# A change to a kernel

A Trainium2 kernel in raw Bass. Each change is traced through the code before it is run; then its result is given, and at the end why.

## The inputs

From the reference program:

~~~python
D_MODEL = 1024
BATCH = 1
SEQ = 256
DEPTH = 2
N_META = 16
N_MIXERS = 2
RMS_EPS = 1e-6
MLA_HEADS = 8
QK_NOPE = 128
QK_ROPE = 64
V_HEAD = 128
Q_LORA = 384
KV_LORA = 256
MLA_WIDTH = MLA_HEADS * V_HEAD
ROPE_BASE = 10000.0
Q_BLOCK = 128
MASK_VALUE = -1e30
LRU_WIDTH = 1024
LRU_BLOCKS = 4
LRU_BLOCK = LRU_WIDTH // LRU_BLOCKS
CONV_WIDTH = 4
LRU_C = 8.0
N_HEADS = 8
HEAD_DIM = 128
N_KV_HEADS = 2
ROPE_FRACTION_DIV = 4
ROPE_THETA = 500000.0
IDX_HEADS = 8
IDX_DIM = 64
TOPK_MAX = 256
CONF_WIDTH = D_MODEL
CONF_KERNEL = 31
SC_WIDTH = D_MODEL
SC_KERNEL = 3
FFN_DIM = 2816
FFN_KERNEL = 3
N_BRANCH = 3
NORM_EPS = 1e-6
Q_COLS = N_HEADS * HEAD_DIM
KV_COLS = N_KV_HEADS * HEAD_DIM
IQ_COLS = IDX_HEADS * IDX_DIM
IK_COLS = IDX_DIM
IW_COLS = IDX_HEADS
A_COLS = 2 * CONF_WIDTH
C_COLS = 3 * SC_WIDTH
G_COLS = N_BRANCH * D_MODEL
_IN_SIZES = (Q_COLS, KV_COLS, KV_COLS, IQ_COLS, IK_COLS, IW_COLS, A_COLS, C_COLS, G_COLS)
N_IN = sum(_IN_SIZES)
DEPTH_3 = 1
RET_HEADS = 4
def setup_inputs(seed=0):
    out = dict(first_inputs(seed))
    for name, value in second_inputs(seed + 1).items():
        if name != "x":
            out[name + "_2"] = value
    for name, value in third_inputs(seed + 2).items():
        if name != "x":
            out[name + "_3"] = value
    return out
def setup_inputs(seed=0):
    import zlib
    import numpy as np
    out = dict(_drawn_inputs(seed))
    spreads = {}
    factors = {'a_norm_g': 6.054,
     'a_q_norm_g': 8.0,
     'a_kv_norm_g': 8.0,
     'b_norm_g': 4.168,
     'b_b_rg': 8.0,
     'b_b_ig': 7.77,
     'q_norm_g_2': 5.581,
     'k_norm_g_2': 5.243,
     'conf_conv_b_2': 4.467,
     'conf_ln_b_2': 8.0,
     'ffn_conv_b_2': 4.617,
     'norm1_w_3': 6.365,
     'q_norm_w_3': 8.0,
     'k_norm_w_3': 8.0,
     'norm2_w_3': 5.666}
    for name, (base, spread) in spreads.items():
        noise = np.random.default_rng([zlib.crc32(name.encode()), seed]).standard_normal(out[name].shape)
        drawn = base * np.exp(spread * noise) if base else spread * noise
        out[name] = __import__('jax').numpy.asarray(drawn.astype(out[name].dtype))
    for name, factor in factors.items():
        out[name] = (out[name] * factor).astype(out[name].dtype)
    return out
~~~

## The kernel

This version passes the check below. Parts that the changes do not touch are left out, as marked.

~~~python
from collections import defaultdict
from contextlib import ExitStack, contextmanager
import numpy as np
import concourse.bass as bass
from concourse import mybir
F32 = mybir.dt.float32
ACT = mybir.ActivationFunctionType
ALU = mybir.AluOpType
AX = mybir.AxisListType
P = 128
D = 1024
ND = D // P
S = 256
# ... lines 14 to 22 left out
CK = 31
TOPK = min(256, S // 4)
def columns(w, cols, nk0=0, nk=None):
# ... lines 26 to 36 left out
def stream_plan():
    out = []
    def add(stage, weight, layer=0, **kw):
        out.append((stage, weight, layer, kw))
    def pl(stage, weight, layer, its, per, nk, cols_of, part=None):
        add(stage, weight, layer, its=its, n=per, size=nk * len(cols_of(0, 0)),
            part=part or (lambda w, it, q: columns(w, cols_of(it, q))))
    seq = lambda base: (lambda it, q: span(base + 512 * it + 256 * q))
    two = lambda a, b: (lambda it, q: span((a, b)[q] + 256 * it))
    def fast(stage, weight, layer, its, per, col):
        add(stage, weight, layer, its=its, n=per, size=2048, part=lambda w, it, q: evens(w, col(it, q)))
# ... lines 48 to 57 left out
    pl("A.v", "a_w_ukv", 0, 1, 1, 2,
       lambda it, q: np.concatenate([256 * h + 128 + span(0, 128) for h in range(8)]))
    pl("A.out", "a_w_out", 0, 2, 2, 8, seq(0))
    pl("B.u0", "b_w_in", 0, 1, 2, 8, seq(0))
    pl("B.u", "b_w_in", 0, 1, 2, 8, seq(512))
    pl("B.g0", "b_w_in", 0, 1, 1, 8, seq(1024))
    add("B.rg", "b_w_rg+b_w_ig", 0, its=1, n=2, size=2048,
        part=lambda w, it, q: np.concatenate([np.concatenate(
            [v[2 * q + c].reshape(2, P, 256).transpose(1, 0, 2) for v in w], 2) for c in range(2)], 1))
    pl("B.g1", "b_w_in", 0, 1, 3, 8, seq(1280))
    pl("B.out", "b_w_out", 0, 2, 2, 8, seq(0))
    for l in range(2):
        n = f"L{l}."
        qo, ko, vo, iqo, iko, ao, co, go = 0, 1024, 1280, 1536, 2048, 2120, 4168, 7240
        pl(n + "a0", "w_in_2", l, 1, 2, 8, two(ao, ao + 1024))
        fast(n + "a", "w_in_2", l, 3, 2, lambda it, q: ao + 256 + 1024 * q + 256 * it)
        fast(n + "q", "w_in_2", l, 4, 1, lambda it, q: qo + 256 * it)
        fast(n + "k", "w_in_2", l, 1, 1, lambda it, q: ko)
        fast(n + "v", "w_in_2", l, 1, 1, lambda it, q: vo)
# ... lines 77 to 83 stand in the diff
        fast(n + "sc", "w_sc_out_2", l, 4, 1, lambda it, q: 256 * it)
        pl(n + "attn0", "w_attn_out_2", l, 1, 1, 8, seq(0))
        fast(n + "attn", "w_attn_out_2", l, 3, 1, lambda it, q: 256 * it + 256)
        pl(n + "o0", "w_o_2", l, 1, 1, 8, seq(0))
        fast(n + "o", "w_o_2", l, 3, 1, lambda it, q: 256 * it + 256)
        pl(n + "up0", "w_up_2", l, 1, 2, 8, two(0, FFN))
        add(n + "up", "w_up_2", l, its=10, n=2, size=2048,
            part=lambda w, it, q: evens(w, FFN * q + 256 * it + 256))
        add(n + "down", "w_down_2", l, its=4, n=3, size=None, part=down_quarters)
    pl("C.mqk0", "w_in_3", 0, 1, 2, 8, seq(3072))
    fast("C.mqk", "w_in_3", 0, 2, 1, lambda it, q: 3584 + 256 * it)
    fast("C.mv", "w_in_3", 0, 2, 1, lambda it, q: 4096 + 256 * it)
    fast("C.rqk", "w_in_3", 0, 4, 1, lambda it, q: 256 * it)
    fast("C.rv", "w_in_3", 0, 4, 1, lambda it, q: 1024 + 256 * it)
    fast("C.rg", "w_in_3", 0, 4, 1, lambda it, q: 2048 + 256 * it)
    fast("C.gate", "w_in_3", 0, 8, 1, lambda it, q: 4608 + 256 * it)
    pl("C.moba", "w_moba_out_3", 0, 1, 2, 4, lambda it, q: span(512 * q, 512))
    pl("C.ret0", "w_ret_out_3", 0, 1, 1, 8, seq(0))
    fast("C.ret", "w_ret_out_3", 0, 3, 1, lambda it, q: 256 * it + 256)
    pl("C.o0", "w_o_3", 0, 1, 1, 8, seq(0))
    fast("C.o", "w_o_3", 0, 3, 1, lambda it, q: 256 * it + 256)
    add("C.up0", "w_ffn_gate_3+w_ffn_up_3", 0, its=1, n=2, size=2048,
        part=lambda w, it, q: columns(w[q], span(0)))
    add("C.up", "w_ffn_gate_3+w_ffn_up_3", 0, its=10, n=2, size=2048,
        part=lambda w, it, q: evens(w[q], 256 * it + 256))
    add("C.down", "w_ffn_down_3", 0, its=3, n=3, size=None, part=down_quarters)
    add("C.down3", "w_ffn_down_3", 0, its=1, n=3, size=None, part=lambda w, it, q: down_part(w, 1, 3 + q))
    return out
DOWN_K = (8, 8, 6)
def down_part(w, it, q):
    k0 = sum(DOWN_K[:q % 3])
    return columns(w, span(512 * it + 256 * (q // 3)), k0, DOWN_K[q % 3])
# ... lines 116 to 122 stand in the diff
    for stage, _, _, kw in plan:
        for it in range(kw["its"]):
            for q in range(kw["n"]):
                slot = sum(used) % 2
                used[slot] += 1
                order[stage, it, q] = (slot, used[slot])
    return order
# ... lines 130 to 143 left out
    at = 0
# ... lines 145 to 149 left out
def pack_params(inputs):
    cols = []
# ... lines 152 to 170 left out
def rope_table(T, dim, rot, base, reps):
# ... lines 172 to 178 left out
    swap = np.zeros((dim, dim), np.float32)
# ... lines 180 to 182 left out
        swap[i, i] = 1
    return np.tile(c, (reps, 1)), np.tile(s, (reps, 1)), np.kron(np.eye(reps, dtype=np.float32), swap)
CONST = {}
def constants():
    parts, at = [], 0
# ... lines 188 to 195 left out
    one, at_row = np.zeros((2, P, 32)), np.arange(P)
# ... lines 197 to 233 left out
class Engine:
# ... lines 235 to 238 left out
    def value(self, sem, n, back=0):
        if self.loop is None:
            return n
        per = self.counts.turns.get((self.name, self.loop[0]), {}).get(sem, 0)
        return n if per == 0 else self.loop[1] * per + n
    def done(self, sem, event=None):
        self.count[sem] += 1
        if event is not None:
            turns = self.loop[2] if self.loop else 1
            per = self.counts.turns.get((self.name, self.loop[0]), {}).get(sem, 0) if self.loop else 0
            self.counts.events[event] = (sem, self.count[sem], per, turns, self.loop[0] if self.loop else None)
        return self.sems[sem], 1
    def step(self, event=None):
        return self.done(self.name + "_step", event)
    def at(self, event):
        sem, n, per, turns, loop = self.counts.event(event)
        if self.loop and loop == self.loop[0]:
            return self.sems[sem], (n if per == 0 else self.loop[1] * per + n)
        return self.sems[sem], n + per * (turns - 1)
# ... lines 258 to 264 left out
    def last(self, before=0):
# ... lines 266 to 280 left out
    def frees(self, key, event=None):
# ... lines 282 to 297 left out
        before = self.value(what, self.count[what])
# ... lines 299 to 302 left out
        self.before = before
# ... lines 304 to 315 left out
def write_program(nc, wstream, params, consts, tokens, out, counts):
# ... lines 317 to 319 left out
    with ExitStack() as ctx:
# ... lines 321 to 329 left out
        xn = sb("xn", [P, ND, TA])
# ... lines 331 to 341 left out
        at = [0]
# ... lines 343 to 348 left out
        def C(name, rows=slice(0, P)):
            a, n = CONST[name]
            return cst[rows, a:a + n]
# ... lines 352 to 357 left out
        iq_halves, q_halves, k_halves = sem("iq_halves"), sem("q_halves"), sem("k_halves")
# ... lines 359 to 363 left out
        up = area(8, TA + 3)
# ... lines 365 to 373 left out
        at[0] = in_b
        uc, tr, ti, aa, ty, hs, yb = (area(8, TA) for _ in range(7))
        xg_b = hs
        at[0] = 0
        cp, ac = area(8, S + CK - 1), area(8, S)
        sg = area(24, S)
        qk0, qk = area(10, S), area(10, S)
        v2 = area(2, 2 * P)
        iq0, iq, ik0, ik = area(4, S), area(4, S), area(1, S), area(1, S)
        scp = area(8, S + 2)
        ys, mg, ya = area(8, S), area(8, S), area(8, S)
# ... lines 385 to 389 left out
        sel = area(2, S)
# ... lines 391 to 402 left out
        at[0] = 0
# ... lines 404 to 423 left out
        sums_at = {("C", part): sum_up_c for part in ("x", "retn", "up")}
        sums_at["C", "mg"] = sums_of(flat(ro))
        for L in ("L0", "L1"):
            sums_at.update({(L, "yc"): sums_of(flat(ac)), (L, "ys"): sums_of(flat(xn[:, :, :])[:, 0:16 * P])})
            sums_at.update({(L, "x"): sum_x_l, (L, "ya"): sum_ya_l, (L, "mg"): sum_mg_l, (L, "up"): sum_up_l})
        for r, ks in enumerate(DOWN_PAIRS):
            for L, where in (("L0", sum_down_l), ("L1", sum_down_l), ("C", sum_down_c)):
                sums_at[L, "down", r] = where[:, :, ks[0]:ks[-1] + 1]
        fast_blocks = [(*stage.split("."), it, q) for stage, _, _, kw in plan if stage in FAST
                       for it in range(kw["its"]) for q in range(kw["n"])]
        def sums_at_k(sums, which, k):
            return sums_at[sums][:, which, k]
        def pairs_of(block):
            return len(DOWN_PAIRS[block[3]]) if block[1] == "down" else 4
        def slot_of(block):
            return order[f"{block[0]}.{block[1]}", block[2], block[3]][0]
        def home_of(block):
# ... lines 441 to 447 stand in the diff
            same = [b for b in fast_blocks[:fast_blocks.index(block)] if home_of(b) == home_of(block)]
            return same[-1] if same else None
        block = ctx.enter_context(nc.Block())
        TILES = {S: ((0, P), (P, P)), TA: ((0, P), (P, P), (2 * P, META))}
        QT = [(0, 128, 128), (128, 128, 256), (256, 16, TA)]
        down_rows = [(0, 8), (8, 8), (16, 6)]
        LN_G, LN_B = "conf_ln_g_2", "conf_ln_b_2"
        def inverse(key, T=S):
            return tmp[:, {"NKV": 0, "NQ": 2, "N3": 2}.get(key, 1), 0:T]
        def causal_heads(e, pe, mm, L, heads, q, k, v, block_of, beside=None, pair=False, ends=True):
# ... lines 458 to 460 left out
            def logits(h):
                for event in ([("C.mqk0", h // 2), (L + "mqkn", h // 4)] if pair else
                              [(L + "rotated", "q"), (L + "rotated", "k")]):
# ... lines 464 to 543 left out
        def _(pe):
# ... lines 545 to 550 left out
            def halves(stage, q, nk, widths, rhs, T, first=True, last=True, held=None, ready=None,
                       token_major=False, between=None, late=0, split=None):
                slot = e.next_block()
                pe.wait_ge(*e.landed(slot))
                total = sum(widths)
                w = ring[:, slot, 0:nk * total].rearrange("p (k c) -> p k c", c=total)
                banks = held or []
                seen, ended = set(), {}
                def multiply(t, off, ks):
                    for k in ks:
                        if ready and k not in seen:
                            turn = isinstance(ready[k][0], tuple)
                            pe.wait_ge(*(e.at_turn(*ready[k]) if turn else e.at(ready[k])))
                        seen.add(k)
                        if token_major:
                            ended[t] = mm(banks[t], slice(0, P), slice(0, total), rhs(k)[:, P * t:P * t + P], w[:, k, :],
                                          start=k == 0, stop=k == nk - 1)
                        else:
                            ended[t] = mm(banks[t], slice(0, widths[t]), slice(0, T), w[:, k, off:off + widths[t]],
                                          rhs(k), start=first and k == 0, stop=last and k == nk - 1)
                def finish(t):
                    done = f"slot_done{slot}" if t == len(widths) - 1 else "main_done"
                    ended[t].then_inc(*e.done(done, ("pe", (stage, q, t)) if last else None))
                    if between and t == 0:
                        between()
                split = split or [(range(nk - late), None)] + ([(range(nk - late, nk), None)] if late else [])
                for part, (ks, meanwhile) in enumerate(split):
                    for t, width in enumerate(widths):
                        if first and part == 0:
                            banks.append(e.take("main", (stage, q, t)))
                            pe.wait_ge(*e.emptied((stage, q, t)))
                        multiply(t, sum(widths[:t]), ks)
                        if part == len(split) - 1:
                            finish(t)
                    if meanwhile:
                        meanwhile()
                return banks
# ... lines 588 to 600 left out
            def fast_block(block, key, plain, sums, first=True, last=True, held=None, ready=None, token_major=False):
                slot, n = e.next_block(), pairs_of(block)
                w = ring[:, slot, 0:4 * n * P].rearrange("p (s k c) -> p s k c", s=4, c=P)
                m = mixed_of(block).rearrange("p (s k c) -> p s k c", s=4, c=P)
                banks = held or {}
                def claim(half):
                    if first:
                        banks[half] = e.take("main", (key, half))
                        pe.wait_ge(*e.emptied((key, half)))
                def product(half, col, weight, act, opens=False):
                    for k in range(n):
                        one, two = (act(k), weight[:, k, :]) if token_major else (weight[:, k, :], act(k))
                        ins = mm(banks[half], slice(0, P), slice(P * col, P * col + P), one, two,
                                 opens and first and k == 0, last and k == n - 1)
                    return ins
                pe.wait_ge(*e.landed(slot))
                claim("x")
                for event in ready or ():
                    pe.wait_ge(*e.at(event))
                product("x", 0, w[:, 0], lambda k: plain(0, k, 0), opens=True)
                product("x", 2, w[:, 3], lambda k: plain(1, k, 0))
                pe.wait_ge(*e.at((sums, "sum", 3)))
                product("x", 1, w[:, 2], lambda k: sums_at_k(sums, 3, k)).then_inc(
                    *e.done(f"slot_done{slot}", ("pe", (key, "x")) if last else None))
                claim("y")
                pe.wait_ge(*e.at(("mix1", block)))
                product("y", 1, m[:, 0], lambda k: sums_at_k(sums, 0, k), opens=True)
                pe.wait_ge(*e.at(("mix1b", block)))
                pe.wait_ge(*e.at((sums, "sum", 2)))
                product("y", 2, m[:, 1], lambda k: sums_at_k(sums, 2, k))
                pe.wait_ge(*e.at(("mix2", block)))
                product("y", 3, m[:, 2], lambda k: sums_at_k(sums, 1, k))
                pe.wait_ge(*e.at(("mixed", block)))
                product("y", 0, m[:, 3], lambda k: plain(1, k, 1)).then_inc(
                    *e.done("main_done", ("pe", (block, "t"))))
                if last:
                    e.counts.events["pe", (key, "y")] = e.counts.events["pe", (block, "t")]
                return banks
            def of_tokens(buf):
                return lambda h, k, t: buf[:, 2 * k + h, P * t:P * t + P]
# ... lines 641 to 666 left out
            def total(key, T, terms):
# ... lines 668 to 761 left out
            for j in range(4):
# ... lines 763 to 765 left out
                mm(b, slice(0, P), slice(0, TA), C("mla.swap"), qr0[:, j, :]).then_inc(*e.side_done(("qr", j)))
# ... lines 767 to 853 left out
            x256 = xk(S)
            for l in range(2):
# ... lines 856 to 862 left out
                pe.wait_ge(*e.at((L + "qk", "sq", 9)))
# ... lines 864 to 878 left out
                for it in range(12):
                    fast_block((F, "g", it, 0), (F, "g", it, 0), of_tokens(xn), (F, "x"))
                    if 2 <= it < 10:
                        query_sums(L + "qk", 8, it - 2, it - 1, "pick", 1, "beside")
                def spread():
                    i0 = CONST["ident"][0]
                    pe.wait_ge(*e.at((L + "qk", "inv")))
                    b = e.take("beside", (L + "qk", "spread", 0))
                    pe.wait_ge(*e.emptied((L + "qk", "spread", 0)))
                    for c in range(2):
                        ins = mm(b, slice(0, P), slice(S * c, S * c + S), cst[:, i0 + c:i0 + c + 1].broadcast_to([P, P]),
                                 tmp[:, 0, 0:S])
                    ins.then_inc(*e.side_done((L + "qk", "spread", 0)))
                def index_products(first, last):
                    for i in range(first, last):
                        t, j = i // 4, i % 4
                        n, r, j2 = P * (t + 1), j // 2, j % 2
                        rows = slice(64 * r, 64 * r + 64)
                        b = e.take("beside", (L + "idx", t, j))
                        pe.wait_ge(*e.emptied((L + "idx", t, j)))
                        for s_ in range(2):
# ... lines 900 to 926 stand in the diff
                    pe.wait_ge(*e.at(event))
                def branch_block(h):
                    part, buf, sums = ("conf", yc, "yc") if h < 4 else ("sc", ys, "ys")
                    fast_block((F, part, h % 4, 0), (F, part, h % 4, 0), of_tokens(buf), (F, sums),
                               ready=[(L + "ys", j) for j in range(ND)] if h == 4 else None)
                causal_heads(e, pe, mm, L, 8, lambda h: qk0[:, h, :], lambda h: qk0[:, 8 + h // 4, :],
                             lambda h, t: v2[:, t, P * (h // 4):P * (h // 4) + P], branch_block)
                halves(L + "attn0", 0, 8, [P, P], lambda k: ya[:, k, :], S, ready=[(L + "ya", h) for h in range(8)], late=2)
                fast_stage(F, "attn", 3, 1, of_tokens(ya), (F, "ya"), None)
                halves(L + "o0", 0, 8, [P, P], lambda k: mg[:, k, :], S,
                       ready=[(L + "attn0", "m", 0, t) for t in range(2)] + [(F, "m", k // 2) for k in range(6)], late=2)
                fast_stage(F, "o", 3, 1, of_tokens(mg), (F, "mg"), None)
# ... lines 939 to 941 left out
            fast_stage("C", "mqk", 2, 1, of_tokens(xn), ("C", "x"), normed("C.n1"))
            fast_stage("C", "mv", 2, 1, of_tokens(xn), ("C", "x"), None, token_major=True)
            fast_stage("C", "rqk", 4, 1, of_tokens(xn), ("C", "x"), None)
# ... lines 945 to 1018 left out
        def _(act):
# ... lines 1020 to 1040 left out
            def boundary(needs, key, buf, gain, xg):
                act.activation(small[:, 58:59], small[:, 62:63], ACT.Sqrt).then_inc(*e.step())
                tiles = 2 if needs[-1] == needs[-2] else 1
                for n in range(ND // tiles):
# ... lines 1045 to 1049 left out
                    for j in pair:
                        act.activation(sq[:, j, 0:buf.shape[2]], buf[:, j, :], ACT.Square).then_inc(*e.step((key, "sq", j)))
# ... lines 1052 to 1129 left out
            for j in range(ND):
                act.wait_ge(*e.at(("B.out", "x", j)))
                act.activation(xg_l[:, j, :], h_res[:, j, META:TA], ACT.Copy,
                               scale=gains_f[:, j:j + 1]).then_inc(*e.step(("L0.n1", "xg", j)))
                act.activation(sq[:, j, 0:S], h_res[:, j, META:TA], ACT.Square).then_inc(*e.step(("N3", "sq", j)))
                act.activation(sq_f[:, j, :], h_res[:, j, META:TA], ACT.Square,
                               scale=G("final_norm_g", j)).then_inc(*e.step(("L0.n1", "sq", j)))
            act.wait_ge(*e.at(("L0.n1", "mean")))
            act.activation(inverse("L0.n1"), inverse("L0.n1"), ACT.Sqrt, scale=1.0 / D).then_inc(*e.step(("L0.n1", "rms")))
# ... lines 1139 to 1162 left out
            def first_product(key):
                act.wait_ge(*e.at(("pe", (key, "x"))))
                b = e.bank_of((key, "x"))
                act.activation(p1c[:, b // 2 % 2, :], psum[b][:, 0:P], ACT.Copy).then_inc(*e.step((key, "p1")))
            for l in range(2):
# ... lines 1168 to 1171 left out
                for t in range(2):
                    act.wait_ge(*e.at((L + "ac0", t)))
                    act.activation(ac[:, t, :], ac[:, t, :], ACT.Tanh, scale=0.5).then_inc(*e.step((L + "ag0", t)))
# ... lines 1175 to 1182 left out
                def gained(it):
                    pair = slice(2 * it, 2 * it + 2)
                    act.wait_ge(*e.at((L + "qk", "sq", 2 * it + 1)))
                    act.activation(qk0[:, pair, :], qk0[:, pair, :], ACT.Copy,
                                   scale=G(f"q_norm_g_2.{l}", 0)).then_inc(*e.step((L + "qg", it)))
                def squares_of(block, first):
                    for part in ("c11", "c12", "c22"):
                        act.wait_ge(*e.at((block, part)))
                    act.activation(sq[:, first:first + 2, 0:S], qk0[:, first:first + 2, :],
                                   ACT.Square).then_inc(*e.step((L + "qk", "sq", first + 1)))
# ... lines 1193 to 1204 left out
                for part in ("c11", "c12", "c22"):
                    act.wait_ge(*e.at(((F, "iq", 1, 0), part)))
                act.wait_ge(*e.at(("iq", "zero")))
                for r in (0, 64):
                    for a, b in ((r, r + 8), (r + 8, r)):
                        act.dma_start(iq[a:a + 8, :, :], iq0[b:b + 8, :, :]).then_inc(iq_halves, 16)
                out_of((L + "ik", 0, 0), ik0[0:72, 0, :], rows=72, event=(L + "ik0",))
                act.wait_ge(*e.at((L + "qg", 3)))
                for a, b in ((0, 16), (16, 0)):
                    act.dma_start(qk[a:a + 16, 0:8, :], qk0[b:b + 16, 0:8, :]).then_inc(q_halves, 16)
                act.wait_ge(*e.at(("pe", (L + "qk", "sum"))))
                act.wait_ge(*e.at((L + "qk", "zero")))
                b = e.bank_of((L + "qk", "sum"))
                act.activation(tmp[0:16, 0, 0:S], psum[b][0:16, 0:S], ACT.Sqrt, scale=1.0 / P,
                               bias=small[0:16, 62:63]).then_inc(*e.frees((L + "qk", "sum"), (L + "qk", "rms")))
# ... lines 1220 to 1229 left out
                act.wait_ge(*e.at(("pe", (L + "qk", "qsum"))))
                b = e.bank_of((L + "qk", "qsum"))
                act.activation(q_scale[:, 0:16], psum[b][:, 0:16], ACT.Sqrt, scale=1.0 / P,
                               bias=small[:, 62:63]).then_inc(*e.frees((L + "qk", "qsum"), (L + "qk", "q_rms")))
                def product_in(c, n):
                    dst = (ys, scp[:, :, 2:S + 2])[n % 2]
                    for t in range(2):
                        out_of((f"{L}cx{c}", n, t), dst[:, 4 * c + 2 * (n // 2) + t, :], event=(f"{L}cx{c}", "in", n, t))
                def index_terms(first, last):
                    for i in range(first, last):
                        t, j = i // 4, i % 4
                        n = P * (t + 1)
                        if i >= 2:
                            act.wait_ge(*e.at((L + "score", t - (j < 2), (j + 2) % 4)))
                        act.wait_ge(*e.at(("pe", (L + "idx", t, j))))
                        b = e.bank_of((L + "idx", t, j))
# ... lines 1246 to 1267 stand in the diff
                    act.activation(yc[:, j, :], ac[:, j, :], ACT.Identity, bias=bias).then_inc(*e.step((L + "z", j)))
                    act.activation(ac[:, j, :], ac[:, j, :], ACT.Tanh, bias=bias).then_inc(*e.step((L + "zt", j)))
                heads(L, probs, probt2,
                      lambda h: out_of((L + "o", h), ya[:, h, :], event=(L + "ya", h)),
                      lambda h: first_product((F, "conf" if h < 4 else "sc", h % 4, 0)))
                for part in ("attn", "o"):
                    for it in range(3):
                        first_product((F, part, it, 0))
# ... lines 1276 to 1279 left out
                for it in range(-1, 10):
                    for q in range(2):
# ... lines 1282 to 1284 left out
                        else:
                            first_product((F, "up", it, q))
                            for part in ("c11", "c12", "c22"):
                                act.wait_ge(*e.at(((F, "up", it, q), part)))
# ... lines 1289 to 1374 left out
            for it in range(-1, 10):
# ... lines 1376 to 1378 left out
                else:
                    first_product(("C", "up", it, 0))
                    for part in ("c11", "c12", "c22"):
                        act.wait_ge(*e.at((("C", "up", it, 0), part)))
# ... lines 1383 to 1396 left out
        def _(pool):
# ... lines 1398 to 1419 left out
            pool.wait_ge(*e.at(("L0.n1", "sq", 0)))
# ... lines 1421 to 1428 left out
            def mix(block):
# ... lines 1430 to 1433 left out
                if block[1:] in (("up", 0, 0), ("a", 0, 0), ("mqk", 0, 0)):
                    pool.wait_ge(*e.at(((block[0], "up" if block[1] == "up" else "x"), "sum", 2)))
# ... lines 1436 to 1452 left out
            for L in ("L0", "L1", "C"):
                if L != "L0":
                    gather(L + ".n1", S, sq)
                for b in fast_blocks:
                    if b[0] == L and b[1:] == ("up", 0, 0):
                        gather(L + ".n2", S, sq)
                    if L == "L0" and b == ("L0", "q", 0, 0):
# ... lines 1460 to 1478 stand in the diff
            e = Engine("dve", dve, sems, counts)
            def tile(buf, j):
                return buf[:, bass.ds(j, 1), :].rearrange("p o t -> p (o t)")
            def stt(out, a, scalar, b, op0, op1):
                return dve.scalar_tensor_tensor(out=out, in0=a, scalar=scalar, in1=b, op0=op0, op1=op1)
            def invert(key, T=S):
# ... lines 1485 to 1491 left out
            def normed(key, xg, T=S):
# ... lines 1493 to 1496 left out
                for j in range(ND):
                    dve.tensor_tensor(xn[:, j, 0:T], xg[:, j, 0:T], factor, ALU.mult).then_inc(*e.step((key, "xn", j)))
# ... lines 1499 to 1507 left out
            def rotate(key, out, src, name, T, event, rows=slice(0, P)):
                dve.wait_ge(*e.at(("pe", key)))
                b = e.bank_of(key)
                dve.tensor_tensor(out, src, C(name + ".cos")[:, 0:T], ALU.mult).then_inc(*e.step())
                dve.wait_ge(*e.last())
                dve.tensor_tensor(tmp[:, 3, 0:T], psum[b][:, 0:T], C(name + ".sin")[:, 0:T], ALU.mult).then_inc(*e.frees(key, (key, "sin")))
                dve.wait_ge(*e.at((key, "sin")))
# ... lines 1515 to 1537 left out
            for key, gain, a, n in (("NQ", "a_q_norm_g", 0, 3), ("NKV", "a_kv_norm_g", 3, 2)):
                for j in range(n):
                    stt(latn[:, a + j, :], lat[:, a + j, :], G(gain, j), inverse(key, TA), ALU.mult,
                        ALU.mult).then_inc(*e.step((key, "xn", j)))
# ... lines 1542 to 1589 left out
            dve.tensor_tensor(tmp[:, 1, :], psum[b][:, 0:TA], C("mla.cos"), ALU.mult).then_inc(*e.frees(("kr", 0), ("krc",)))
            dve.wait_ge(*e.at(("pe", ("kr", 1))))
            b = e.bank_of(("kr", 1))
            dve.tensor_tensor(tmp[:, 3, :], psum[b][:, 0:TA], C("mla.sin"), ALU.mult).then_inc(*e.frees(("kr", 1), ("krs",)))
# ... lines 1594 to 1651 left out
            for j in range(ND):
                dve.tensor_scalar(up[:, j, 0:3], zero[:, 0:3], 0.0, None, ALU.mult).then_inc(*e.step())
# ... lines 1654 to 1659 left out
            for p in range(0, ND, 2):
                for j in (p, p + 1):
                    dve.wait_ge(*e.at(("up", j)))
# ... lines 1663 to 1724 left out
            dve.wait_ge(*e.at(("pe", ("L0.n1", "sum"))))
            b = e.bank_of(("L0.n1", "sum"))
            stt(inverse("L0.n1"), inverse("N3"), RMS_EPS * D, psum[b][:, 0:S], ALU.mult,
                ALU.add).then_inc(*e.frees(("L0.n1", "sum"), ("L0.n1", "mean")))
# ... lines 1729 to 1784 left out
            def rotate_pair(key, p, out, src, name, event):
                cos, sin = (C(f"{name}.{f}")[:, 0:S].unsqueeze(1).broadcast_to([P, 2, S]) for f in ("cos", "sin"))
                o = out[:, 2 * p:2 * p + 2, :]
                dve.tensor_tensor(o, src[:, 2 * p:2 * p + 2, :], cos, ALU.mult).then_inc(*e.step((key, "cos", p)))
                dve.wait_ge(*e.at(("pe", (key, p))))
                b = e.bank_of((key, p))
                dve.tensor_tensor(tmp[:, 2:4, 0:S], psum[b][:, :].rearrange("p (n t) -> p n t", t=S), sin,
                                  ALU.mult).then_inc(*e.frees((key, p), (key, "sin", p)))
                dve.wait_ge(*e.at((key, "cos", p)))
                dve.wait_ge(*e.at((key, "sin", p)))
                dve.tensor_tensor(o, o, tmp[:, 2:4, 0:S], ALU.add).then_inc(*e.step(event))
                dve.wait_ge(*e.at(event))
            def rotate_in_place(a, halves, name, rows, event):
                cos, sin = (C(f"{name}.{f}", rows)[:, 0:S].unsqueeze(1).broadcast_to(a.shape) for f in ("cos", "sin"))
                dve.tensor_tensor(halves, halves, sin, ALU.mult).then_inc(*e.step((event, "sin")))
                dve.tensor_tensor(a, a, cos, ALU.mult).then_inc(*e.step((event, "cos")))
                dve.wait_ge(*e.at((event, "sin")))
                dve.wait_ge(*e.at((event, "cos")))
                dve.tensor_tensor(a, a, halves, ALU.add).then_inc(*e.step(event))
# ... lines 1804 to 1839 left out
            def unite(key, out, cols, *after, token_major=False):
                view = out[:, :, cols:cols + S].rearrange("p t (n c) -> p n t c" if token_major else "p n (t c) -> p n t c", c=P)
                for event in after:
                    dve.wait_ge(*e.at(event))
                x, y = psum[e.bank_of((key, "x"))], psum[e.bank_of((key, "y"))]
                p1 = p1c[:, e.bank_of((key, "x")) // 2 % 2, :]
                u2, u4 = partial[:, 0, :], partial[:, 1, :]
                dve.wait_ge(*e.at((key, "p1")))
                dve.tensor_tensor(view[:, 0, 0, :], x[:, 2 * P:3 * P], p1,
                                  ALU.add).then_inc(*e.step((key, "c11")))
                dve.wait_ge(*e.at(("pe", (key, "y"))))
                dve.tensor_tensor(u2, y[:, 3 * P:4 * P], p1, ALU.add).then_inc(*e.step((key, "u2")))
                dve.wait_ge(*e.at((key, "u2")))
                dve.tensor_tensor(partial[:, 1:3, :], y[:, P:3 * P].rearrange("p (n t) -> p n t", t=P),
                                  partial[:, 0:1, :].broadcast_to([P, 2, P]), ALU.add).then_inc(*e.step((key, "u34")))
                dve.wait_ge(*e.at((key, "u34")))
                dve.tensor_tensor(view[:, 1, 0, :], x[:, P:2 * P], u4, ALU.add).then_inc(*e.frees((key, "x"), (key, "c12")))
                dve.tensor_tensor(view[:, :, 1, :], y[:, 0:2 * P].rearrange("p (n t) -> p n t", t=P),
                                  partial[:, 2:3, :].broadcast_to([P, 2, P]), ALU.add).then_inc(*e.frees((key, "y"), (key, "c22")))
                for part in ("c11", "c12", "c22"):
                    dve.wait_ge(*e.at((key, part)))
# ... lines 1861 to 1884 left out
            for l in range(2):
                L = f"L{l}."
                g = lambda name: f"{name}.{l}"
                for j in range(ND):
                    dve.memset(cp[:, j, 0:CK - 1], 0.0).then_inc(*e.step())
                    dve.memset(scp[:, j, 0:2], 0.0).then_inc(*e.step())
# ... lines 1891 to 1895 left out
                for j in range(ND):
                    dve.wait_ge(*e.at((L + "n1", "xn", j)))
# ... lines 1898 to 1915 left out
                dve.memset(tmp[:, 0, 0:S], 0.0).then_inc(*e.step((L + "qk", "zero")))
                def convolved(lo, hi):
                    for n in range(lo, hi):
                        j, k = 2 * (n // (2 * CK)) + n % 2, n % (2 * CK) // 2
                        acc, weight = both_p[:, n % 2, :], G(g("conf_conv_w_2"), CK * j + k)
                        if k == 0:
                            if n >= 2 * CK:
                                dve.wait_ge(*e.at((L + "ac", j - 2)))
                            dve.tensor_scalar(acc, cp[:, j, 0:S], weight, G(g("conf_conv_b_2"), j), ALU.mult,
                                              ALU.add).then_inc(*e.step((L + "tap", j, k)))
                        else:
                            dve.wait_ge(*e.at((L + "tap", j, k - 1)))
                            stt(ac[:, j, :] if k == CK - 1 else acc, cp[:, j, k:k + S], weight, acc, ALU.mult,
                                ALU.add).then_inc(*e.step((L + "ac", j) if k == CK - 1 else (L + "tap", j, k)))
# ... lines 1930 to 1945 left out
                dve.tensor_tensor(ik[:, 0, :], psum[b][:, 0:S], C("idx.cos"), ALU.mult).then_inc(*e.step((L + "ikc",)))
                dve.tensor_tensor(tmp[:, 3, 0:S], psum[b][:, S:2 * S], C("idx.sin"), ALU.mult).then_inc(*e.frees((L + "ik",), (L + "iks",)))
# ... lines 1948 to 1953 left out
                def scores(first, last):
                    for i in range(first, last):
                        t, j = i // 4, i % 4
                        n = P * (t + 1)
                        score = tmp[:, t, 0:n]
                        dve.wait_ge(*e.at((L + "rel", t, j)))
                        for r in range(2):
                            src = C(f"mask{t}") if (j, r) == (0, 0) else score
                            head = 32 + 8 * t + 2 * (2 * (j % 2) + r) + j // 2
# ... lines 1963 to 1995 stand in the diff
                        dve.wait_ge(*e.at((L + "scp", j)))
                        dve.tensor_scalar(ys[:, j, :], scp[:, j, 0:S], G(g("sc_conv_w_2"), 3 * j), None,
                                          ALU.mult).then_inc(*e.step((L + "sct", j, 0)))
                    for k in (1, 2):
                        for j in range(4 * c, 4 * c + 4):
                            dve.wait_ge(*e.at((L + "sct", j, k - 1)))
                            stt(ys[:, j, :], scp[:, j, k:k + S], G(g("sc_conv_w_2"), 3 * j + k), ys[:, j, :],
                                ALU.mult, ALU.add).then_inc(*e.step((L + "sct", j, k)))
                def branch_b(q):
                    for t in range(2):
# ... lines 2006 to 2008 left out
                        dve.tensor_tensor(ys[:, j, :], psum[e.bank_of(key)][:, 0:S], ys[:, j, :],
                                          ALU.mult).then_inc(*e.frees(key, (L + "ys", j)))
# ... lines 2011 to 2027 left out
                dve.wait_ge(*e.at((L + "ln", "rms")))
                dve.reciprocal(sq[:, 0, 0:S], sq[:, 0, 0:S]).then_inc(*e.step((L + "ln", "inv")))
                dve.wait_ge(*e.at((L + "ln", "inv")))
                for j in range(ND):
                    stt(ac[:, j, :], ac[:, j, :], G(g(LN_G), j), sq[:, 0, 0:S], ALU.mult, ALU.mult).then_inc(*e.step((L + "zn", j)))
                short_conv(1)
                branch_b(0)
                for j in range(ND):
                    dve.wait_ge(*e.at((L + "zt", j)))
                    stt(yc[:, j, :], ac[:, j, :], 1.0, yc[:, j, :], ALU.add, ALU.mult).then_inc(*e.step((L + "yc", j)))
# ... lines 2038 to 2047 left out
                for t in range(2):
                    n = P * (t + 1)
                    dve.wait_ge(*e.at((L + "kept", t)))
                    stt(sel[:, t, 0:n], pen[:, t, 0:n], NEG, C(f"mask{t}"), ALU.mult, ALU.add).then_inc(*e.step((L + "sel", t)))
                branch_b(3)
                def short_sums(h):
# ... lines 2054 to 2059 left out
                    one, two, out, op, n = ((a21, a22, s1, ALU.add, 0), (s1, a11, s2, ALU.subtract, 1),
                                            (a12, s2, s4, ALU.subtract, 3), (a11, a21, s3, ALU.subtract, 2))[h]
                    if h == 0:
                        for j in range(ND):
                            dve.wait_ge(*e.at((L + "ys", j)))
                    if h in (1, 2):
                        dve.wait_ge(*e.at(((F, "ys"), "sum", h - 1)))
                    dve.tensor_tensor(out, one, two, op).then_inc(*e.step(((F, "ys"), "sum", n)))
                def branches_part(h):
# ... lines 2069 to 2071 left out
                    tiles = slice(2 * n, 2 * n + 2)
# ... lines 2073 to 2078 left out
                    if h > 4:
                        dve.tensor_tensor(mg[:, tiles, :], mg[:, tiles, :], dst, ALU.add).then_inc(*e.step((F, "merged", n)))
                        dve.wait_ge(*e.at((F, "merged", n)))
                for t in range(2):
                    dve.wait_ge(*e.at((L + "sel", t)))
                heads(L, probs, lambda t: sel[:, t, 0:P * (t + 1)], branches_part, short_sums)
                branches_part(8)
                for h in range(8):
                    dve.wait_ge(*e.at((L + "ya", h)))
# ... lines 2088 to 2091 left out
                for it in range(3):
                    tiles = slice(2 * it + 2, 2 * it + 4)
# ... lines 2094 to 2097 left out
                    dve.tensor_tensor(mg[:, tiles, :], mg[:, tiles, :], tmp[:, 0:2, 0:S], ALU.add).then_inc(*e.step((F, "m", it)))
# ... lines 2099 to 2141 left out
                for j in range(ND):
                    dve.wait_ge(*e.at((L + "n2", "xn", j)))
# ... lines 2144 to 2165 left out
            for j in range(ND):
                dve.wait_ge(*e.at(("C.n1", "xn", j)))
# ... lines 2168 to 2181 left out
            def rotated(p):
# ... lines 2183 to 2245 left out
            for it in range(3):
                tiles = slice(2 * it + 2, 2 * it + 4)
# ... lines 2248 to 2251 left out
                dve.tensor_tensor(mg3[:, tiles, :], mg3[:, tiles, :], tmp[:, 0:2, 0:S], ALU.add).then_inc(*e.step(("C", "m", it)))
# ... lines 2253 to 2272 left out
            for j in range(ND):
                dve.wait_ge(*e.at(("C.n2", "xn", j)))
# ... lines 2275 to 2287 left out
                dve.tensor_tensor(hf3[:, 2 * it + 2:2 * it + 4, :], fo3, fo_p[1], ALU.mult).then_inc(*e.step(("C", "hf", it + 1)))
# ... lines 2289 to 2304 left out
        for it in range(kw["its"]):
# ... lines 2306 to 2326 left out
~~~

## The check

Each version is built for the chip and then run in the instruction-level simulator with its race detector on. The run must end, and the outputs must be finite and agree with the reference within bounds. A version can fail by a data race, a semaphore race, a deadlock, NaN or inf, wrong values, a read of memory that it has not written, or a refusal by the build. The simulator fills memory that was never written with NaN and refuses most reads of bytes that still belong to an earlier tile.

## Change 1, to the kernel above

~~~diff
--- before.py
+++ after.py
@@ -77,7 +77,7 @@
         fast(n + "iq", "w_in_2", l, 2, 1, lambda it, q: iqo + 256 * it)
         pl(n + "ik", "w_in_2", l, 1, 1, 8, lambda it, q: span(iko, 72))
         fast(n + "g", "w_in_2", l, 12, 1, lambda it, q: go + 256 * it)
-        pl(n + "cx0", "w_in_2", l, 2, 2, 8, two(co + 1024, co + 2048))
+        fast(n + "cx0", "w_in_2", l, 2, 2, lambda it, q: co + 1024 + 1024 * q + 256 * it)
         pl(n + "cx1", "w_in_2", l, 2, 2, 8, two(co + 1536, co + 2560))
         pl(n + "cb", "w_in_2", l, 2, 2, 8, seq(co))
         fast(n + "conf", "w_conf_out_2", l, 4, 1, lambda it, q: 256 * it)
@@ -116,7 +116,7 @@
 DOWN_PAIRS = (range(0, 4), range(4, 8), range(8, 11))
 def down_quarters(w, it, q):
     return quarters(w, 256 * it, [2 * k for k in DOWN_PAIRS[q]], 1)
-FAST = [f"L{l}.{part}" for l in range(2) for part in ("a", "q", "k", "v", "iq", "g", "conf", "sc", "attn", "o", "up", "down")]
+FAST = [f"L{l}.{part}" for l in range(2) for part in ("a", "q", "k", "v", "iq", "g", "cx0", "conf", "sc", "attn", "o", "up", "down")]
 FAST += [f"C.{part}" for part in ("mqk", "mv", "rqk", "rv", "rg", "gate", "ret", "o", "up", "down")]
 def block_order(plan):
     order, used = {}, [0, 0]
@@ -441,7 +441,7 @@
             first = slot_of((*block[:2], 0, 0))
             if slot_of(block) == first:
                 return "h_res"
-            return "c" if block[0] == "C" else {"a": "ya", "q": "ya", "k": "ya", "v": "ya", "iq": "ya", "g": "ya", "conf": "iq", "sc": "iq", "attn": "iq", "o": "iq", "up": "mg", "down": "mg"}[block[1]]
+            return "c" if block[0] == "C" else {"a": "ya", "q": "ya", "k": "ya", "v": "ya", "iq": "ya", "g": "ya", "cx0": "ya", "conf": "iq", "sc": "iq", "attn": "iq", "o": "iq", "up": "mg", "down": "mg"}[block[1]]
         def mixed_of(block):
             return mixed[home_of(block)][:, 0:4 * pairs_of(block) * P]
         def before_in_home(block):
@@ -900,27 +900,29 @@
                             ins = mm(b, slice(0, P), slice(S * s_, S * s_ + n),
                                      iq0[rows, 2 * j2 + s_, P * t:P * t + P], ik[rows, 0, 0:n])
                         ins.then_inc(*e.side_done((L + "idx", t, j)))
-                halves(L + "cx0", 0, 8, [P, P], x256, S)
+                def cx0(F, n):
+                    fast_block((F, "cx0", n // 2, n % 2), (F, "cx0", n // 2, n % 2), of_tokens(xn), (F, "x"))
+                cx0(F, 0)
                 spread()
-                halves(L + "cx0", 1, 8, [P, P], x256, S)
-                halves(L + "cx0", 2, 8, [P, P], x256, S)
+                cx0(F, 1)
+                cx0(F, 2)
                 pe.wait_ge(*e.at((L + "ikr",)))
                 pe.wait_ge(*e.at((L + "iqr",)))
                 index_products(0, 3)
-                halves(L + "cx0", 3, 8, [P, P], x256, S)
+                cx0(F, 3)
                 index_products(3, 6)
                 halves(L + "cx1", 0, 8, [P, P], x256, S)
                 index_products(6, 8)
+                halves(L + "cx1", 1, 8, [P, P], x256, S)
                 centre_sums(L + "ln", 1, lambda j: sel[:, 0, :], [(L + "ln", "total")])
-                halves(L + "cx1", 1, 8, [P, P], x256, S)
                 halves(L + "cx1", 2, 8, [P, P], x256, S)
+                halves(L + "cx1", 3, 8, [P, P], x256, S)
                 b = e.take("beside", (L + "ln", "var"))
                 pe.wait_ge(*e.emptied((L + "ln", "var")))
                 for n, (event, j) in enumerate((((L + "ln", "acc"), 0), ((L + "ln", "sq", 6), 6), ((L + "ln", "sq", 7), 7))):
                     pe.wait_ge(*e.at(event))
                     ins = mm(b, slice(0, P), slice(0, S), C("ones"), sq[:, j, 0:S], n == 0, n == 2)
                 ins.then_inc(*e.side_done((L + "ln", "var")))
-                halves(L + "cx1", 3, 8, [P, P], x256, S)
                 for q in range(4):
                     halves(L + "cb", q, 8, [P, P], x256, S)
                 for event in [(L + "yc", j) for j in range(ND)]:
@@ -1246,22 +1248,22 @@
                         two = psum[b][:, :].rearrange("p (r n) -> p r n", r=2)[:, :, 0:n]
                         dst = rel[:, j % 2, :].rearrange("p (r n) -> p r n", r=2)[:, :, 0:n]
                         act.activation(dst, two, ACT.Relu).then_inc(*e.frees((L + "idx", t, j), (L + "rel", t, j)))
-                product_in(0, 0)
-                product_in(0, 1)
+                first_product((F, "cx0", 0, 0))
+                first_product((F, "cx0", 0, 1))
                 act.wait_ge(*e.at((L + "qkn", 0)))
                 for a, b in ((0, 16), (16, 0)):
                     act.dma_start(qk[a:a + 16, 8:10, :], qk0[b:b + 16, 8:10, :]).then_inc(k_halves, 16)
-                product_in(0, 2)
+                first_product((F, "cx0", 1, 0))
                 index_terms(0, 3)
-                product_in(0, 3)
+                first_product((F, "cx0", 1, 1))
                 index_terms(3, 6)
                 product_in(1, 0)
                 index_terms(6, 8)
+                product_in(1, 1)
                 centred_squares(L + "ln", 8, lambda j: ac[:, j, :])
-                product_in(1, 1)
                 product_in(1, 2)
+                product_in(1, 3)
                 root((L + "ln", "var"), sq[:, 0, 0:S], D, RMS_EPS, (L + "ln", "rms"))
-                product_in(1, 3)
                 for j in range(8):
                     bias = G(f"{LN_B}.{l}", j)
                     act.wait_ge(*e.at((L + "zn", j)))
@@ -1460,19 +1462,35 @@
                         pool.memset(iq[:, :, :], 0.0).then_inc(*e.step(("iq", "zero")))
                     if b[0] == L:
                         mix(b)
-                    if L == "L0" and b == ("L0", "g", 11, 0):
+                    tile = (1, 2, 4, 5, 7, 8, 9, 10)
+                    if L == "L0" and b[:2] == ("L0", "g") and b[2] in tile:
                         pool.wait_ge(*e.at(("N3", "inv")))
-                        for j in range(ND):
+                        for j in (tile.index(b[2]),):
                             pool.tensor_tensor(out=x_res[:, j, :], in0=x_res[:, j, :], in1=tmp[:, 2, 0:S],
                                                op=ALU.mult).then_inc(*e.step(("N3", "xn", j)))
                     if b[0] == L and b[1] == "g":
-                        for j in {3: (1,), 6: (2, 3), 11: (4, 5, 6, 7)}.get(b[2], ()):
+                        for j in {3: (1,), 6: (2, 3), 11: (4, 5)}.get(b[2], ()):
                             one = ac[:, 0, :] if j == 1 else sel[:, 0, :]
                             event = (L + ".ln", "total") if j == 7 else (L + ".ln", "part", j)
                             pool.wait_ge(*e.at((L + ".ac", j)))
                             pool.tensor_tensor(out=sel[:, 0, :], in0=one, in1=ac[:, j, :], op=ALU.add).then_inc(*e.step(event))
                             pool.wait_ge(*e.at(event))
-                    if b == (L, "g", 11, 0):
+                    if b == (L, "cx0", 1, 1):
+                        q, swap = qk0[0:32, 0:8, :], qk[0:32, 0:8, :]
+                        cos, sin = (C(f"attn.{f}", slice(0, 32))[:, 0:S].unsqueeze(1).broadcast_to(q.shape)
+                                    for f in ("cos", "sin"))
+                        pool.wait_ge(q_halves, 32 * (int(L[1]) + 1))
+                        pool.tensor_tensor(out=swap, in0=swap, in1=sin, op=ALU.mult).then_inc(*e.step((L + ".rot", "sin")))
+                        pool.tensor_tensor(out=q, in0=q, in1=cos, op=ALU.mult).then_inc(*e.step((L + ".rot", "cos")))
+                        pool.wait_ge(*e.at((L + ".rot", "sin")))
+                        pool.wait_ge(*e.at((L + ".rot", "cos")))
+                        pool.tensor_tensor(out=q, in0=q, in1=swap, op=ALU.add).then_inc(*e.step((L + ".rotated", "q")))
+                        for j in (6, 7):
+                            one = ac[:, 0, :] if j == 1 else sel[:, 0, :]
+                            event = (L + ".ln", "total") if j == 7 else (L + ".ln", "part", j)
+                            pool.wait_ge(*e.at((L + ".ac", j)))
+                            pool.tensor_tensor(out=sel[:, 0, :], in0=one, in1=ac[:, j, :], op=ALU.add).then_inc(*e.step(event))
+                            pool.wait_ge(*e.at(event))
                         gather(L + ".ln", S, sq)
         @block.vector
         def _(dve):
@@ -1963,33 +1981,39 @@
                             stt(score, rel[:, j % 2, S * r:S * r + n], small[:, head:head + 1],
                                 src, ALU.mult, ALU.add).then_inc(*e.step((L + "score", t, j)))
                             dve.wait_ge(*e.last())
+                def cx0_in(n):
+                    tiles = slice(n // 2 * 2, n // 2 * 2 + 2)
+                    out, cols = (scp[:, tiles, :], 2) if n % 2 else (ys[:, tiles, :], 0)
+                    unite((F, "cx0", n // 2, n % 2), out, cols)
                 for it in range(12):
                     unite((F, "g", it, 0), sg[:, 2 * it:2 * it + 2, :], 0)
                     if it < 11:
                         convolved(90 + 10 * it, 100 + 10 * it)
-                convolved(200, 208)
+                convolved(200, 214)
+                cx0_in(0)
                 spread_norm(L + "qk", range(1), G(g("k_norm_g_2"), 0), qk0[:, 8:10, :], qk0[:, 8:10, :], L + "qkn")
                 query_scales(L + "qk", P ** -0.5)
-                convolved(208, 224)
                 dve.wait_ge(iq_halves, 64 * (l + 1))
                 rotate_in_place(iq0[:, :, :], iq[:, :, :], "idx", slice(0, P), (L + "iqr",))
-                convolved(224, 232)
+                cx0_in(1)
+                convolved(214, 224)
+                cx0_in(2)
                 dve.wait_ge(*e.at((L + "iws",)))
                 scores(0, 3)
+                convolved(224, 232)
+                cx0_in(3)
+                scores(3, 6)
                 convolved(232, 8 * CK)
-                scores(3, 6)
                 scores(6, 8)
                 if l == 0:
                     for j in range(ND):
                         dve.wait_ge(*e.at(("N3", "xn", j)))
                 centred(L + "ln", 8, lambda j: ac[:, j, :])
-                dve.wait_ge(q_halves, 32 * (l + 1))
-                rotate_in_place(qk0[0:32, 0:8, :], qk[0:32, 0:8, :], "attn", slice(0, 32), (L + "rotated", "q"))
                 dve.wait_ge(k_halves, 32 * (l + 1))
                 rotate_in_place(qk0[0:32, 8:10, :], qk[0:32, 8:10, :], "attn", slice(0, 32), (L + "rotated", "k"))
                 def short_conv(c):
                     for j in range(4 * c, 4 * c + 4):
-                        for q in range(2):
+                        for q in range(2) if c else ():
                             dve.wait_ge(*e.at((f"{L}cx{c}", "in", 2 * (j % 4 // 2) + q, j % 2)))
                         dve.tensor_tensor(scp[:, j, 2:S + 2], ys[:, j, :], scp[:, j, 2:S + 2], ALU.mult).then_inc(*e.step((L + "scp", j)))
                     for j in range(4 * c, 4 * c + 4):
~~~

### Trace

1. Hunks in order.
- `stream_plan`: `cx0` goes from `pl` to `fast`, still 2 x 2 blocks of 2048.
- `FAST` gains `"cx0"`, and `home_of` maps it to `ya` or `h_res`.
- PE: four `halves(L + "cx0", ...)` become `fast_block`. `centre_sums` and the variance product each move behind one more `cx1` block.
- ACT: `product_in(0, n)` becomes `first_product`. The squares and `root` move in step with PE.
- Pool: the N3 multiplications spread over eight `g` blocks. Partial sums 6 and 7, the q rotation and `gather` move behind the mix of `cx0,1,1`.
- DVE: `cx0_in` is added, `convolved` is recut, the q rotation is gone, and `short_conv(0)` loses its waits.

2. Weight columns. The old start was `(co+1024, co+2048)[q] + 256*it`, the new one `co + 1024 + 1024 * q + 256 * it`. For (0,0), (0,1), (1,0), (1,1) both give co+1024, co+2048, co+1280, co+2304. Size stays 2048 = 4·4·128, so ring order and slot use do not shift. PE visits n = 0..3 as (n//2, n%2), which is plan order.

3. Destinations. Old: n even to `ys`, n odd to `scp[:, :, 2:S+2]`, tiles 2*(n//2)+t. New: n=0 gives `ys[:, 0:2]` with cols 0, n=1 gives `scp[:, 0:2]` with cols 2, n=3 gives `scp[:, 2:4]`. `unite` slices `cols:cols + S`, so 2:258 of 258 columns. The ranges match and columns 0:2 keep their memset zeros.

4. Does `short_conv(0)` still have its inputs ordered? The removed waits named `(f"{L}cx0", "in", ...)`, which ACT no longer produces. `for q in range(2) if c else ()` skips them for c=0 only. The new writer is DVE itself, and `unite` ends by waiting on c11, c12 and c22. That closes the same-engine read after write. For c=1, `product_in(1, 0..3)` still signals all four.

5. PSUM banks. Each `cx0` block takes an x and a y bank where `halves` took two, so rotation is unchanged. ACT copies columns 0:P of x after `("pe", (key, "x"))`. DVE reads x only after `(key, "p1")`, and PE goes on into y, another bank. x is freed at c12, after both reads of `p1`. `p1c` alternates by `b // 2 % 2`, as for the `g` blocks directly before. The size of the main group is left out, but stride and order are those of `g`.

6. Mixing. `fast_blocks` follows the plan, so `cx0` comes after `g,11`. In `ya` the mix takes 4·4·128 = 2048 columns, equal to `area(8, S)`. The next writer of `ya` is `(L + "ya", h)` on ACT, after PE's attention product, which PE issues behind all `cx0` products. That use is over by then. The bodies of `mix` and of the stream's waits are left out, but both are driven by block and `FAST`.

7. Sums. `cx0` reads `(F, "x")` sums, whose life now reaches past `g,11`. Does anything overwrite them, such as DVE's new writes into `ys` and `scp`? The location `sum_x_l` is in a left-out line, so the printed lines cannot close this. What they show is that `xn` stays live for `cx1` and `cb` through `x256`, and that `sc` sums enter `xn` only at `short_sums`. This remains a residual risk.

8. The q rotation on Pool. The event `(L + ".rotated", "q")` with L="L0" is `("L0.rotated", "q")`. PE asks for `(L + "rotated", "q")` with L="L0.", the same tuple. Pool waits `q_halves` for 32 then 64: two DMAs of 16 per layer. Those DMAs follow `(L + "qg", 3)`, so gained q and its halves have landed. Sin and cos products write disjoint buffers, and both are waited on before the add. All operands are SBUF, with the same 32 partitions, so no Q7 core reads another's partitions. The Trainium skill's GPSIMD page bars only PSUM and unsynchronised cross-core reads here. DVE concurrently touches tiles 8:10, which are disjoint from 0:8.

9. Can the L1 increments meet the L0 wait? L1's DMAs depend on L1 q, behind L0 attention, behind L0's `rotated` from Pool after that wait. They cannot.

10. Convolution ranges: 200–214, 214–224, 224–232, 232–248, contiguous. ac 4 and 5 end by n=186, inside `convolved(180, 190)` after `unite` of g 9. Pool waits for them only after mixing g 11, so g 9 is never blocked. ac 6 and 7 end at 248.

11. Cycle test for the middle. PE runs cx0(0), spread, cx0(1), cx0(2), then waits `ikr` and `iqr`. DVE reaches `iqr` after cx0_in(0), the k norm and the iq rotation, needing only cx0(0) and spread. ACT reaches the k DMA after first_product(0,1), which needs cx0(1) alone. For cx0(3), two blocks back is cx0(1), emptied by cx0_in(1) before `scores(0, 3)`. `scores(0, 3)` needs rel 0..2, which ACT produces before first_product(1,1). cx0_in(3) then precedes `scores(3, 6)`, and rel 3 needs only score 1. No cycle.

12. Cycle test for the tail. `convolved(232, 8 * CK)` gives ac 7, Pool gives `total`, PE reads it after cx1(1). cx1(0) needs banks freed by cx0_in(2) or cx0_in(3), both earlier on DVE. `scores(6, 8)` needs ACT's `index_terms(6, 8)`, which follows product_in(1,0). ACT then does product_in(1,1), whose product PE issues before `centre_sums`, and next the squares. cx1(3) reuses cx1(1)'s banks, already emptied. The variance product needs the gathered squares, for which Pool waits only on ACT. `root` follows product_in(1,3), whose product PE issues before the variance. It resolves.

13. Pool's delayed `gather` still precedes the `conf` mix into `iq`. The gather depends on squares that ACT issues after `index_terms(6, 8)`, so the index products are over before `iq` is overwritten.

14. N3. `tile` lists eight block numbers, mapping to j = 0..7, each once. DVE still waits on all eight before `centred`. `tmp[:, 2]` is untouched in between: scores use rows 0 and 1, ik uses row 3. The wait on `("N3", "inv")` now comes at g 1. Its producer is left out; were it behind DVE's g loop the kernel would hang, but `N3` squares are taken before the layers and its mean feeds `L0.n1`, which points to an early event.

15. Weighing. Columns, destinations and events close on printed lines; banks and the four-engine order lean also on left-out ones (the size of the main group, the bodies of `mix` and `gather`). The riskiest new access is Pool's in-place write of `qk0[0:32, 0:8, :]`, closed by `pool.wait_ge(q_halves, ...)` and PE's wait on `rotated`. What stays open besides is the unseen home of `sum_x_l` and the unseen producer of N3's `inv`; nothing printed shows a fault there. The forecast is a pass.

Verdict before the run: it passes the check (chance of passing: 77 in 100).

### Result

The version passed the check. It also gave the right result on a Trainium2 chip.

## Why change 1 passed

A near version deadlocked:

~~~text
DeadlockException: Deadlock detected!
simulate(): machine quiescent with 29 timeline(s) still parked — deadlock:
  core 0 I-11810: parked on SemWait { wait: SyncWait { sync_type: semaphore, id: 101, ant_name: Some("dve_step"), wait_mode: sem_ge_imm, wait_value: Some(662), wait_reg: None }, receive_overhead_ns: 8 }
  core 0 I-13541: parked on SemWait { wait: SyncWait { sync_type: semaphore, id: 100, ant_name: Some("act_step"), wait_mode: sem_ge_imm, wait_value: Some(180), wait_reg: None }, receive_overhead_ns: 8 }
[cut]
~~~

From that version to this one:

~~~diff
--- before.py
+++ after.py
@@ -1464,5 +1464,5 @@
                         mix(b)
                     tile = (1, 2, 4, 5, 7, 8, 9, 10)
-                    if b[:2] == ("L0", "g") and b[2] in tile:
+                    if L == "L0" and b[:2] == ("L0", "g") and b[2] in tile:
                         pool.wait_ge(*e.at(("N3", "inv")))
                         for j in (tile.index(b[2]),):
~~~

The delicate place is the Pool's spread N3 work. Its code stands inside `for L in ("L0", "L1", "C"):` and `for b in fast_blocks:`, so every block is visited three times. `if L == "L0" and b[:2] == ("L0", "g") and b[2] in tile:` admits only the first visit, and `tile.index(b[2])` then gives j = 0 to 7 once each.

The near version lacked `L == "L0"`. Each `("N3", "xn", j)` step was then issued three times, and `self.counts.events[event]` is overwritten each time, so `e.at` names the last one, in the "C" pass. DVE waits for it at `if l == 0:`, before `centred`. The Pool must first pass `gather(L + ".n1", S, sq)` for L1, which likely needs layer 1 input that DVE has not yet helped produce. That is a cycle. The rule is in the code (`done` and `at`).

The message shows 29 parked timelines. The two printed wait on `dve_step` 662 and `act_step` 180; neither names an event, so the message alone does not tie them to N3, but the one-condition diff leaves no other cause. Had it run on, `x_res` would have been multiplied three times by what `tmp[:, 2, 0:S]` held at each pass (not run).

The new `cx0` path holds because `unite` waits for `c11`, `c12` and `c22` before `short_conv(0)`.

The trace in hindsight. Steps 4, 11 and 12 decided the forecast, closing the `cx0` reads and the engine order. Step 14 reached the delicate place, but its "each once" holds only through `L == "L0"`, which it never named; the three passes of the Pool loop were not run by hand. Recounted: `tile` has eight entries, ac 4 and 5 end at n = 185, ac 6 and 7 at n = 247. Steps 5, 6, 7, 12 and 14 leaned on left-out lines: the bank group, the body of `mix`, `sum_x_l`, the body of `gather`, the N3 `inv` producer. The pass and the right chip result settle these doubts for this version. Step 7's and step 14's open faults are not present.

To carry over. When work is moved under a new condition inside nested loops, count how often the condition is true over all outer passes: a repeated `done` re-records its event, and an early wait then points at the last occurrence.
